# A change to a kernel

A Trainium2 kernel in Tile for eight cores. Each change is traced through the code before it is run; then its result is given, and at the end why.

## The inputs

From the reference program:

~~~python
D_MODEL = 1024
BATCH = 1
SEQ = 2048
DEPTH = 1
ATTN_HEADS = 8
KV_HEADS = 2
Q_PER_KV = ATTN_HEADS // KV_HEADS
HEAD_DIM = 64
D_ATTN = ATTN_HEADS * HEAD_DIM
D_KV = KV_HEADS * HEAD_DIM
WINDOW = 128
BLOCK = 128
NUM_BUCKETS = 32
MAX_DISTANCE = 128
D_SSM = 512
SSM_GROUP = 16
N_SSM_GROUPS = D_SSM // SSM_GROUP
SSM_STATE = 64
N_DIRS = 2
N_BRANCHES = 2
EPS = 1e-6
NEG_INF = -1e30
D_IN = D_ATTN + 2 * D_KV + D_ATTN + 2 * D_SSM + N_BRANCHES * D_MODEL
SPLITS = (D_ATTN,
          D_ATTN + D_KV,
          D_ATTN + 2 * D_KV,
          2 * D_ATTN + 2 * D_KV,
          2 * D_ATTN + 2 * D_KV + D_SSM,
          2 * D_ATTN + 2 * D_KV + 2 * D_SSM)
kernel_name = "hybrid_gated_swa_s5_block"
_drawn_inputs = setup_float32
def setup_float32(seed: int = 0) -> dict:
    key = jax.random.key(0)
    ks = jax.random.split(key, 24)
    nrm = lambda k, shape, scale: jax.random.normal(k, shape, jnp.float32) * scale
    L, G, P, C = DEPTH, N_SSM_GROUPS, SSM_STATE, SSM_GROUP
    a_im_init = math.pi * jnp.arange(P, dtype=jnp.float32)
    return {
        "x": nrm(ks[0], (BATCH, SEQ, D_MODEL), 1.0),
        "norm_gain": 1.0 + nrm(ks[1], (L, D_MODEL), 0.02),
        "w_in": nrm(ks[2], (L, D_MODEL, D_IN), D_MODEL ** -0.5),
        "b_gate": nrm(ks[3], (L, N_BRANCHES * D_MODEL), 0.02),
        "attn_sink": nrm(ks[4], (L, ATTN_HEADS), 0.5),
        "rel_bias_table": nrm(ks[5], (NUM_BUCKETS, ATTN_HEADS), 0.5),
        "ssm_a_re": -0.5 + nrm(ks[6], (L, N_DIRS, G, P), 0.01),
        "ssm_a_im": a_im_init + nrm(ks[7], (L, N_DIRS, G, P), 0.01),
        "ssm_log_dt": jax.random.uniform(ks[8], (L, N_DIRS, G), jnp.float32,
                                         math.log(1e-3), math.log(1e-1)),
        "ssm_b_re": nrm(ks[9], (L, N_DIRS, G, P, C), (2 * C) ** -0.5),
        "ssm_b_im": nrm(ks[10], (L, N_DIRS, G, P, C), (2 * C) ** -0.5),
        "ssm_c_re": nrm(ks[11], (L, N_DIRS, G, C, P), (2 * P) ** -0.5),
        "ssm_c_im": nrm(ks[12], (L, N_DIRS, G, C, P), (2 * P) ** -0.5),
        "ssm_d": nrm(ks[13], (L, D_SSM), 1.0),
        "w_glu": nrm(ks[14], (L, D_SSM, D_SSM), D_SSM ** -0.5),
        "b_glu": nrm(ks[15], (L, D_SSM), 0.02),
        "w_branch_attn": nrm(ks[16], (L, D_ATTN, D_MODEL), D_ATTN ** -0.5),
        "w_branch_ssm": nrm(ks[17], (L, D_SSM, D_MODEL), D_SSM ** -0.5),
        "w_out": nrm(ks[18], (L, D_MODEL, D_MODEL), D_MODEL ** -0.5),
        "final_norm_gain": 1.0 + nrm(ks[19], (D_MODEL,), 0.02),
    }
def setup_float32(seed=0):
    import zlib
    import numpy as np
    out = dict(_drawn_inputs(seed))
    spreads = {}
    factors = {'norm_gain': 8.0,
     'b_gate': 21.74,
     'attn_sink': 8.0,
     'rel_bias_table': 3.25,
     'ssm_a_re': 64.0,
     'ssm_a_im': 46.2,
     'ssm_log_dt': 46.528,
     'ssm_b_re': 64.0,
     'ssm_b_im': 64.0,
     'ssm_c_re': 64.0,
     'ssm_c_im': 63.936,
     'b_glu': 40.097,
     'final_norm_gain': 8.044}
    for name, (base, spread) in spreads.items():
        noise = np.random.default_rng([zlib.crc32(name.encode()), seed]).standard_normal(out[name].shape)
        drawn = base * np.exp(spread * noise) if base else spread * noise
        out[name] = __import__('jax').numpy.asarray(drawn.astype(out[name].dtype))
    for name, factor in factors.items():
        out[name] = (out[name] * factor).astype(out[name].dtype)
    return out
def setup_inputs():
    return {k: jnp.asarray(v).astype(jnp.bfloat16) for k, v in setup_float32(0).items()}
~~~

## The kernel

This version passes the check below. Parts that the changes do not touch are left out, as marked.

~~~python
import math
import numpy as np
import ml_dtypes
from concourse import mybir
import concourse.bass as bass
from concourse.libnrt import PhysicalAddress, get_dma_mask_from_physical
from concourse.replica_groups import logical_to_physical_core_id
BF = mybir.dt.bfloat16
F32 = mybir.dt.float32
FH = mybir.dt.float16
AF = mybir.ActivationFunctionType
OP = mybir.AluOpType
AX = mybir.AxisListType
S8 = ("core_a", "core_b", "hbm")
GROUPS = [list(range(8))]
PI = math.pi
MAGIC = 1.5 * 2.0 ** 23
TWO_PI_HI = 6.28125
TWO_PI_LO = 2 * math.pi - 6.28125
EPS = 1e-6
def input_shard_spec():
    return {}
def rev_last(ap):
    dims = [list(d) for d in ap.ap]
    step, n = dims[-1]
    dims[-1] = [-step, n]
    return bass.AP(ap.tensor, ap.offset + step * (n - 1), dims)
# ... lines 28 to 42 left out
class Arena:
    def __init__(self, pool, size):
        self.pool = pool
        self.unit = 32
        self.state = np.zeros(size // 32, np.int64)
        self.step = 0
        self.where = {}
        self.peak = 0
    def tile(self, name, shape, dt, size):
        n = (int(np.prod(shape[1:])) * size + 31) // 32
        best = None
        st = self.state
        busy = np.concatenate([[0], np.cumsum(st < 0)])
        for o in range(0, len(st) - n + 1):
            if busy[o + n] - busy[o]:
                continue
            if o and st[o - 1] == st[o] and best is not None:
                continue
            key = int(st[o:o + n].max())
            if best is None or key < best[0]:
                best = (key, o)
        assert best is not None, (name, n * 32, int((st >= 0).sum()) * 32)
        o = best[1]
        st[o:o + n] = -1
        self.where[name] = (o, n)
        self.peak = max(self.peak, int((st < 0).sum()) * 32)
        return self.pool.tile(shape, dt, name=name, offset=o * 32)
    def free(self, *names):
        self.step += 1
        for name in names:
            o, n = self.where.pop(name)
            self.state[o:o + n] = self.step
def kernel(tc, ins, outs):
    nc = tc.nc
    V, A, G, PE, SY = nc.vector, nc.scalar, nc.gpsimd, nc.tensor, nc.sync
# ... lines 78 to 94 left out
    with ExitStack() as es:
        SIZE = 153 * 1024
        P = es.enter_context(tc.sbuf_pool(name="arena", bufs=1))
        W = es.enter_context(tc.sbuf_pool(name="work", bufs=2))
        W4 = es.enter_context(tc.sbuf_pool(name="work4", bufs=4))
        ps = es.enter_context(tc.psum_pool(name="ps", bufs=6))
        pt = es.enter_context(tc.psum_pool(name="pt", bufs=2))
        DR = es.enter_context(tc.tile_pool(name="dr", bufs=1, space=bass.MemoryType.DRAM))
        es.enter_context(tc.manual_schedule())
        ar_ = Arena(P, SIZE)
        free = ar_.free
        def T(name, shape, dt=BF):
            return ar_.tile(name, shape, dt, 4 if dt == F32 else 2)
        def load_w(name, src, c0, c1, parts=2):
            a = src.shape[1]
            t_ = T(name, [128, a, c1 - c0])
            st = a // parts
            for i in range(parts):
                SY.dma_start(out=t_[:, st * i:st * i + st, :], in_=src[:, st * i:st * i + st, c0:c1])
            return t_
        def tt_(o, a, b, op, eng=V):
            eng.tensor_tensor(out=o, in0=a, in1=b, op=op)
# ... lines 117 to 121 left out
        A.dma_start(out=cst[:], in_=cst_c[:, :])
        ident, onehot, sel = cst[:, 0:128], cst[0:33, 128:640], cst[:, 640:768]
        vrow = T("vrow", [24, 128])
        A.dma_start(out=vrow[0:8, :], in_=ins["norm_gain"][0].rearrange("(k p) -> k p", p=128))
        A.dma_start(out=vrow[8:24, :], in_=ins["b_gate"][0].rearrange("(k p) -> k p", p=128))
# ... lines 127 to 140 left out
        SY.dma_start(out=xh[:, 0:1, :], in_=x[bass.ds(((pid + 7) % 8) * 256 + 128, 128), :].rearrange("(t p) d -> p t d", p=128))
        SY.dma_start(out=xh[:, 1:2, :], in_=x[bass.ds(((pid + 1) % 8) * 256, 128), :].rearrange("(t p) d -> p t d", p=128))
# ... lines 143 to 149 left out
        SY.dma_start(out=iota[:], in_=iota_c[0].partition_broadcast(128))
        tab = T("tab", [33, 8])
        V.memset(tab[32:33, :], -1e30)
        SY.dma_start(out=tab[0:32, :], in_=ins["rel_bias_table"][:, :])
        wq = load_w("wq", w_in, 0, 512)
        sink = T("sink", [128, 8])
        SY.dma_start(out=sink[:], in_=ins["attn_sink"][0].partition_broadcast(128))
        edge = T("edge", [128, 256])
        SY.dma_start(out=edge[:], in_=edge_c[bass.ds(pid, 1), :].to_broadcast([128, 256]))
        bglu = T("bglu", [128, 512])
        V.memset(bglu[:].bitcast(F32), 0.0)
        SY.dma_start(out=bglu[0:1, :], in_=ins["b_glu"][:, :])
        wkv = load_w("wkv", w_in, 512, 768, 1)
        wza = load_w("wza", w_in, 768, 1280)
        warm = T("warm", [128, 512])
        V.memset(warm[:].bitcast(F32), 0.0)
        wps = ps.tile([128, 512], F32, name="wps", tag="mm")
        def keep_warm(n):
            for i in range(n):
                PE.matmul(wps[:], lhsT=warm[:, 0:128], rhs=warm[:], start=True, stop=True)
# ... lines 170 to 179 left out
        V.tensor_copy(out=ident16[:], in_=ident)
# ... lines 181 to 186 left out
        def n_sq(tt):
            if tt == 1:
                V.tensor_tensor_reduce(out=junk[:], in0=xtile[tt], in1=xtile[tt], scale=1.0 / 1024, scalar=EPS,
                                       op0=OP.mult, op1=OP.add, accum_out=ss[:, tt:tt + 1])
            else:
                A.activation(out=junk2[:], in_=xtile[tt], func=AF.Square, scale=1.0 / 32, accum_out=ss[:, tt:tt + 1])
        mhalf = T("mhalf", [128, 1], F32)
        V.memset(mhalf[:, 0:1], -0.5)
        def rpow(dst, src):
            G.tensor_tensor(out=dst, in0=src, in1=mhalf[:, 0:1], op=OP.pow)
        def n_rs(tt):
            if tt != 1:
                V.tensor_scalar(out=ss[:, tt:tt + 1], in0=ss[:, tt:tt + 1], scalar1=EPS, scalar2=None, op0=OP.add)
            rpow(rstd[:, tt:tt + 1], ss[:, tt:tt + 1])
        def n_xn(tt):
            xns[tt] = W.tile([128, 128], FH, name="xdg")
            V.tensor_scalar_mul(out=xns[tt][:], in0=ident16[:], scalar1=rstd[:, tt:tt + 1])
        def n_tp(tt):
            for k4 in range(2):
                tps[tt, k4] = pt.tile([128, 4, 128], F32, name="tp", tag="tp")
                for k in range(4):
                    kk = 512 * k4 + 128 * k
                    PE.matmul(tps[tt, k4][:, k, :], lhsT=xtile[tt][:, kk:kk + 128], rhs=xns[tt][:], start=True, stop=True)
        def n_ev(tt):
            gain = vec[:, 0:8]
            for k4 in range(2):
                ks = slice(4 * k4, 4 * k4 + 4)
                V.tensor_tensor(out=hT[:, ks, 128 * tt:128 * tt + 128], in0=tps[tt, k4][:],
                                in1=gain[:, ks].unsqueeze(2).to_broadcast([128, 4, 128]), op=OP.mult)
        OWN = slice(128, 384)
        def proj(dst_ps, w_t, cols, rhs_slice):
            for k in range(8):
                PE.matmul(dst_ps, lhsT=w_t[:, k, cols], rhs=hT[:, k, rhs_slice], start=(k == 0), stop=(k == 7))
        wu = T("wu", [128, 8, 512])
        def wu_perm(i, op):
            op(out=wu[:, 2 * i:2 * i + 2, :].rearrange("p k (r a c) -> p k r a c", r=8, a=4),
               in_=wu0[:, 2 * i:2 * i + 2, :].rearrange("p k (a r c) -> p k r a c", a=4, r=8))
        def sm(name, n=4):
            return T(name, [128, n], F32)
        TURN = 1.0 / (2 * PI)
        x1, f0, n0, r1, f1, n1, r16 = (sm(a) for a in ("x1", "f0", "n0", "r1", "f1", "n1", "r16t"))
        def frac(dst, src, tmp):
            V.tensor_scalar(out=tmp, in0=src, scalar1=MAGIC, scalar2=None, op0=OP.add)
            V.scalar_tensor_tensor(out=dst, in0=tmp, scalar=-MAGIC, in1=src, op0=OP.add, op1=OP.subtract)
        turns = T("turns", [128, 4, 145], F32)
        tmpn = T("tmpn", [128, 4, 145], F32)
# ... lines 233 to 236 left out
        def f_chain1():
            tt_(f0[:], ai, dt[:], OP.mult)
            tt_(x1[:], ar, dt[:], OP.mult)
            V.tensor_scalar(out=f0[:], in0=f0[:], scalar1=TURN, scalar2=None, op0=OP.mult)
            tt_(xt[:], x1[:].unsqueeze(2).to_broadcast([128, 4, 17]), b4(iota, 0, 17), OP.mult)
            A.activation(out=epw[:], in_=xt[:], func=AF.Exp)
            frac(r1[:], f0[:], n0[:])
        def f_chain2():
            V.tensor_scalar(out=f1[:], in0=r1[:], scalar1=16.0, scalar2=None, op0=OP.mult)
            frac(r16[:], f1[:], n1[:])
            tt_(turns[:, :, 0:17], r1[:].unsqueeze(2).to_broadcast([128, 4, 17]), b4(iota, 0, 17), OP.mult)
            tt_(turns[:, :, 17:145], r16[:].unsqueeze(2).to_broadcast([128, 4, 128]), b4(iota, 17, 145), OP.mult)
        def f_chain3():
            frac(turns[:], turns[:], tmpn[:])
        n_sq(1)
        n_sq(2)
        vps = pt.tile([128, 24], BF, name="vps", tag="tp")
        PE.transpose(vps[:], vrow[:], ident[0:24, 0:24])
        vec = T("vec", [128, 24], F32)
        V.tensor_copy(out=vec[:], in_=vps[:])
        gain = vec[:, 0:8]
        hb_gate = T("hb_gate", [128, 16], F32)
        V.tensor_scalar_mul(out=hb_gate[:], in0=vec[:, 8:24], scalar1=0.5)
        keep_warm(5)
        n_rs(1)
# ... lines 262 to 266 left out
        for i, nm in enumerate(("re", "im")):
            b_t = T("b_" + nm, [128, 4, 16])
            for g in range(2):
                eng, p_ = (G, gpid) if i * 2 + g < 3 else (SY, pid)
                src = ins["ssm_b_" + nm][0].rearrange("d (q g r) p c -> g p (d q) r c", q=2, g=2)[g][:, :, bass.ds(p_, 1), :]
                eng.dma_start(out=b_t[64 * g:64 * g + 64], in_=src.rearrange("p a r c -> p a (r c)"))
            braw.append(b_t)
        n_tp(1)
        n_xn(2)
        keep_warm(1)
        n_ev(1)
        n_tp(2)
        keep_warm(4)
        n_ev(2)
# ... lines 281 to 288 left out
        def u_ct(ct):
            up = ps.tile([128, 256], F32, name="up", tag="mm")
            proj(up[:], wu, slice(128 * ct, 128 * ct + 128), OWN)
            for hi in range(2):
                src = up[64 * hi:64 * hi + 64, :].rearrange("p (m j) -> p j m", j=4)
                (V.tensor_copy if hi == 0 or ct >= 2 else A.copy)(out=snd[:, 2 * ct + hi], in_=src)
        u_ct(0)
        vps2 = pt.tile([128, 10], BF, name="vps2", tag="tp")
        PE.transpose(vps2[:], vrow2[:], ident[0:10, 0:10])
        ldb = T("ldb", [4, 2, 64])
        V.tensor_copy(out=ldb[:], in_=ldt[:].unsqueeze(2).to_broadcast([4, 2, 64]))
        lps = pt.tile([128, 4], BF, name="lps", tag="tp")
        vec2 = T("vec2", [128, 10], F32)
        V.tensor_copy(out=vec2[:], in_=vps2[:])
        PE.transpose(lps[:], ldb[:].rearrange("a g p -> a (g p)"), ident[0:4, 0:4])
        dt = T("dt", [128, 4], F32)
        A.activation(out=dt[:], in_=lps[:], func=AF.Exp)
        ar, ai = vec2[:, 2:6], vec2[:, 6:10]
        f_chain1()
# ... lines 308 to 312 left out
        u_ct(1)
        n_rs(3)
        f_chain3()
        n_xn(3)
        u_ct(2)
        u_ct(3)
        tvp = ps.tile([8, 512], F32, name="tvp", tag="mm")
        PE.matmul(tvp[:], lhsT=tab[:], rhs=onehot, start=True, stop=True)
        tv = T("tv", [8, 512])
        V.tensor_copy(out=tv[:], in_=tvp[:])
        tvd = DR.tile([8, 512], BF, name="tvd")
        bias = T("bias", [128, 8, 384])
        base = tvd[:]
        cm_u = tc.collective(replica_groups=GROUPS, shared_outs=[ut[:]], sems=1)
        cc = cm_u.__enter__()
        (recv,) = cc.sems
        inc = 0
        for q in range(2):
            inc += cc.remote_dma_broadcast_einops(ut[:, q], snd[32 * q:32 * q + 32], remote_sem=recv,
                                                  rearrange="R c S j m -> S (j c) R m")
        cc.wait_inc(recv, inc, acquire=[ut[:]])
        cm_u.__exit__(None, None, None)
        n_tp(0)
        n_tp(3)
        sn = T("sn", [128, 4, 145], F32)
        cs = T("cs", [128, 4, 145], F32)
        SIN2 = 2 * PI * (1 - 2e-7)
        A.activation(out=cs[:], in_=turns[:], func=AF.Sin, scale=SIN2 / 2)
        A.activation(out=sn[:], in_=turns[:], func=AF.Sin, scale=SIN2)
        A.activation(out=cs[:], in_=cs[:], func=AF.Square, scale=math.sqrt(2.0))
        n_ev(0)
        n_ev(3)
        tt_(den[:], ar, ar, OP.mult)
        tt_(dtmp[:], ai, ai, OP.mult)
        tt_(den[:], den[:], dtmp[:], OP.add)
        V.tensor_scalar(out=nai[:], in0=ai, scalar1=-1.0, scalar2=None, op0=OP.mult)
        V.reciprocal(out=den[:], in_=den[:])
        diagd = T("diagd", [128, 2, 128])
        for q in range(2):
            V.tensor_scalar_mul(out=diagd[:, q, :], in0=ident, scalar1=vec2[:, q:q + 1])
        free("wu0", "wu", "xh", "vrow", "warm")
        SY.dma_start(out=tvd[:], in_=tv[:])
        SY.dma_start(out=bias[:], in_=bass.AP(base.tensor, base.offset, [[1, 128], [512, 8], [1, 384]]))
        wga = [load_w("wga0", w_in, 2304, 2816), load_w("wga1", w_in, 2816, 3328)]
        nsink = T("nsink", [128, 8], F32)
        V.tensor_scalar(out=nsink[:], in0=sink[:], scalar1=-1.0, scalar2=None, op0=OP.mult)
        qT = T("qT", [128, 4, 256], FH)
        KT = T("KT", [128, 2, 512], FH)
        Vt = T("Vt", [128, 4, 128], FH)
        def q_t(t):
            qp = ps.tile([128, 256], F32, name="qp", tag="mm")
            proj(qp[:], wq, slice(128 * t, 128 * t + 128), OWN)
            A.mul(out=qT[:, t, :].rearrange("p (b q) -> p b q", b=2), in_=rev_last(qp[:].rearrange("p (b q) -> p b q", b=2)), mul=0.125)
        def k_all():
            kp = ps.tile([128, 512], F32, name="kp", tag="mm")
            proj(kp[:], wkv, slice(0, 128), slice(0, 512))
            for g in range(2):
                for hi in range(2):
                    A.copy(out=KT[64 * hi:64 * hi + 64, g, :], in_=kp[64 * g:64 * g + 64, :])
        def v_all():
            vp = ps.tile([128, 4, 128], F32, name="vp", tag="mm")
            for tt in range(4):
                for k in range(8):
                    PE.matmul(vp[:, tt, :], lhsT=hT[:, k, 128 * tt:128 * tt + 128], rhs=wkv[:, k, 128:256], start=(k == 0), stop=(k == 7))
            A.copy(out=Vt[:], in_=vp[:])
        aT = T("aT", [128, 4, 256])
        sza = T("sza", [128, 4, 256])
        zas = {}
        def za_t(t):
            zp = ps.tile([128, 256], F32, name="zp", tag="mm")
            proj(zp[:], wza, slice(128 * t, 128 * t + 128), OWN)
            th_ = W.tile([128, 256], F32, name="th_", tag="th")
            A.activation(out=th_[:], in_=zp[:], func=AF.Tanh, scale=0.5)
            zas[t] = th_, zp
        def za_v(t):
            th_, zp = zas.pop(t)
            V.scalar_tensor_tensor(out=sza[:, t, :], in0=th_[:], scalar=1.0, in1=zp[:], op0=OP.add, op1=OP.mult)
        V.tensor_scalar(out=cs[:], in0=cs[:], scalar1=-1.0, scalar2=1.0, op0=OP.mult, op1=OP.add)
        pw = [T("pw_re", [128, 4, 17], F32), T("pw_im", [128, 4, 17], F32)]
        tt_(pw[0][:], epw[:], cs[:, :, 0:17], OP.mult)
        tt_(pw[1][:], epw[:], sn[:, :, 0:17], OP.mult)
        ctmp = [T(f"ctmp{i}", [128, 64], F32) for i in range(4)]
        def cmul(o_re, o_im, a_re, a_im, b_re, b_im, shape):
            n_ = int(np.prod(shape[1:]))
            t = [u[:, 0:n_] if len(shape) == 2 else u[:, 0:n_].rearrange("p (a b) -> p a b", a=shape[1]) for u in ctmp]
            tt_(t[0], a_re, b_re, OP.mult)
            tt_(t[1], a_im, b_im, OP.mult)
            tt_(t[2], a_re, b_im, OP.mult)
            tt_(t[3], a_im, b_re, OP.mult)
            tt_(o_re, t[0], t[1], OP.subtract)
            tt_(o_im, t[2], t[3], OP.add)
        pX = {}
        for d in range(2):
            dq = slice(2 * d, 2 * d + 2)
            for ri in range(2):
                t_ = T(f"pV{d}{ri}", [128, 2, 16, 16])
                lo = pw[ri][:, dq, 0:16]
                A.copy(out=t_[:], in_=(rev_last(lo) if d == 0 else lo).unsqueeze(3).to_broadcast([128, 2, 16, 16]))
                pX[0, d, ri] = t_
        for d in range(2):
            dq = slice(2 * d, 2 * d + 2)
            for ri in range(2):
                hi_ = pw[ri][:, dq, 1:17]
                pX[1, d, ri] = (hi_ if d == 0 else rev_last(hi_)).unsqueeze(3).to_broadcast([128, 2, 16, 16])
        q_t(0)
        q_t(1)
        Ct = []
        for ri in range(2):
            cps = pt.tile([128, 4, 16], BF, name="cps", tag="tp")
            for a in range(4):
                PE.transpose(cps[:, a, :], craw[ri][:, 2 * a:2 * a + 2, :].rearrange("c g p -> c (g p)"), ident[0:16, 0:16])
            c_ = T(f"Ct{ri}", [128, 4, 16])
            A.mul(out=c_[:], in_=cps[:], mul=1.0 if ri == 0 else -1.0)
            Ct.append(c_)
        q_t(2)
        q_t(3)
        V.tensor_scalar(out=nre[:], in0=pw[0][:, :, 1], scalar1=-1.0, scalar2=None, op0=OP.add)
        cf = [sm("cf_re"), sm("cf_im")]
        cmul(cf[0][:], cf[1][:], nre[:], pw[1][:, :, 1], ar, nai[:], [128, 4])
        tt_(cf[0][:], cf[0][:], den[:], OP.mult)
        tt_(cf[1][:], cf[1][:], den[:], OP.mult)
        bb = [T("bb_re", [128, 4, 16]), T("bb_im", [128, 4, 16])]
        bcf = lambda a: a[:].unsqueeze(2).to_broadcast([128, 4, 16])
        cmul(bb[0][:], bb[1][:], braw[0][:], braw[1][:], bcf(cf[0]), bcf(cf[1]), [128, 4, 16])
        for g in range(2):
            hp = slice(64 * g, 64 * g + 64)
            for ri in range(2):
                A.copy(out=CB[ri][hp, :, 16 * g:16 * g + 16], in_=Ct[ri][hp])
        k_all()
        v_all()
        rtb = [T("rtb_c", [128, 4, 128]), T("rtb_s", [128, 4, 128])]
        rdec = T("rdec", [128, 4, 128], F32)
        vtmp = [T(f"vtmp{i}", [128, 2, 16, 16]) for i in range(4)]
        ftmp = [T(f"ftmp{i}", [128, 2, 16, 16]) for i in range(4)]
        def outer(d, which, eng, tmp, c_, dst, so):
            dq = slice(2 * d, 2 * d + 2)
            bj = [pX[which, d, ri] if which else pX[which, d, ri][:] for ri in range(2)]
            bc_ = [a[:, dq].unsqueeze(2).to_broadcast([128, 2, 16, 16]) for a in c_]
            tt_(tmp[0][:], bj[0], bc_[0], OP.mult, eng)
            tt_(tmp[1][:], bj[1], bc_[1], OP.mult, eng)
            tt_(tmp[2][:], bj[0], bc_[1], OP.mult, eng)
            tt_(tmp[3][:], bj[1], bc_[0], OP.mult, eng)
            for g in range(2):
                hp = slice(64 * g, 64 * g + 64)
                tt_(dst(0, hp, g), tmp[0][hp], tmp[1][hp], OP.add if which else OP.subtract, eng)
                tt_(dst(1, hp, g), tmp[2][hp], tmp[3][hp], OP.subtract if which else OP.add, eng)
        def vdst(d):
            so = 0 if d == 0 else 3
            return lambda ri, hp, g: Vs[d, ri][hp, :, so:so + 16, 16 * g:16 * g + 16]
        def fdst(d):
            return lambda ri, hp, g: Fs[ri][hp, 2 * d:2 * d + 2, :, 16 * g:16 * g + 16]
        att = {}
        def a_sc(qb, g, t):
            if t == 0:
                att[qb, g] = dict(nm=W.tile([128, 4], F32, name="nm"), sums=W.tile([128, 4], F32, name="sums"),
                                  Pb=W.tile([128, 4, 384], FH, name="Pb"))
            s_ = att[qb, g]
            ec = slice(0, 128) if qb == 0 else slice(256, 384)
            h = 4 * g + t
            sc = ps.tile([128, 384], F32, name="sc", tag="mm")
            hp = slice(64 * (t % 2), 64 * (t % 2) + 64)
            PE.matmul(sc[:], lhsT=qT[hp, h // 2, 128 * qb:128 * qb + 128],
                      rhs=KT[hp, g, 128 * qb:128 * qb + 384], start=True, stop=False)
            PE.matmul(sc[:, ec], lhsT=sel[hp], rhs=edge[hp, 128 * qb:128 * qb + 128], start=False, stop=True)
            S_ = W4.tile([128, 384], F32, name="S_")
            s_[t] = S_
            V.tensor_tensor_reduce(out=S_[:], in0=sc[:], in1=bias[:, h, :], scale=-1.0, scalar=nsink[:, h:h + 1],
                                   op0=OP.add, op1=OP.min, accum_out=s_["nm"][:, t:t + 1])
        def a_exp(qb, g, t):
            s_ = att[qb, g]
            S_ = s_[t]
            A.activation(out=s_["Pb"][:, t, :], in_=S_[:], func=AF.Exp, bias=s_["nm"][:, t:t + 1], scale=-1.0, accum_out=s_["sums"][:, t:t + 1])
        def a_score(qb, g, t):
            a_sc(qb, g, t)
            a_exp(qb, g, t)
        def a_norm(qb, g):
            s_ = att[qb, g]
            es_ = W.tile([128, 4], F32, name="es_")
            tt_(es_[:], s_["nm"][:], sink[:, 4 * g:4 * g + 4], OP.add)
            A.activation(out=es_[:], in_=es_[:], func=AF.Exp)
            tt_(es_[:], es_[:], s_["sums"][:], OP.add)
            rd = W.tile([128, 4], F32, name="rd")
            V.reciprocal(out=rd[:], in_=es_[:])
            s_["dg"] = W.tile([128, 4, 128], FH, name="dg")
            for t in range(4):
                V.tensor_scalar(out=s_["dg"][:, t, :], in0=ident16[:], scalar1=rd[:, t:t + 1], scalar2=0.25, op0=OP.mult, op1=OP.mult)
        def a_pv(qb, g):
            s_ = att[qb, g]
            if g == 0:
                att[qb, "av"] = ps.tile([128, 512], F32, name="av", tag="mm")
            av = att[qb, "av"]
            PT = W.tile([128, 3, 512], FH, name="PT")
            for kb in range(3):
                tp = (ps if kb == 2 else pt).tile([128, 4, 128], F32, name="tpp", tag="mm" if kb == 2 else "tp")
                for t in range(4):
                    PE.matmul(tp[:, 2 * (t % 2) + t // 2, :], lhsT=s_["Pb"][:, t, 128 * kb:128 * kb + 128], rhs=s_["dg"][:, t, :], start=True, stop=True)
                (V.tensor_copy if kb == 1 and qb + g else A.copy)(out=PT[:, kb, :], in_=tp[:].rearrange("p a b -> p (a b)"))
            s_["PT"] = PT
        def a_pv2(qb, g):
            s_ = att[qb, g]
            av, PT = att[qb, "av"], s_["PT"]
            for kb in range(3):
                for hi in range(2):
                    PE.matmul(av[64 * hi:64 * hi + 64, 256 * g:256 * g + 256], lhsT=Vt[:, qb + kb, 64 * g:64 * g + 64],
                              rhs=PT[:, kb, 256 * hi:256 * hi + 256], start=(kb == 0), stop=(kb == 2))
            if g == 1:
                tt_(aT[:, :, 128 * qb:128 * qb + 128], rev_last(av[:].rearrange("p (t q) -> p t q", t=4)), sza[:, :, 128 * qb:128 * qb + 128], OP.mult)
        outer(0, 1, G, ftmp, Ct, fdst(0), 0)
        outer(0, 0, V, vtmp, bb, vdst(0), 0)
# ... lines 522 to 525 left out
        A.copy(out=rtb[0][:], in_=cs[:, :, 17:145])
        A.mul(out=rtb[1][:], in_=sn[:, :, 17:145], mul=-1.0)
        A.copy(out=rdec[:], in_=epw[:, :, 16:17].to_broadcast([128, 4, 128]))
        V.memset(rdec[:, :, 0:1], 0.0)
        free("b_re", "b_im", "c_re", "c_im", "iota", "ldb", "dt", "x1", "f0", "n0", "r1", "f1", "n1", "r16t",
             "turns", "tmpn", "xt", "epw", "sn", "cs", "pw_re", "pw_im", "nre", "den", "dtmp", "nai", "cf_re", "cf_im",
             "bb_re", "bb_im", "Ct0", "Ct1", *[f"pV{d}{r}" for d in range(2) for r in range(2)],
             *[f"ctmp{i}" for i in range(4)], *[f"vtmp{i}" for i in range(4)], *[f"ftmp{i}" for i in range(4)])
        tga = T("tga", [128, 8, 256])
        def ga_ct(ct):
            gp = ps.tile([128, 256], F32, name="gp", tag="mm")
            proj(gp[:], wga[ct // 4], slice(128 * (ct % 4), 128 * (ct % 4) + 128), OWN)
            A.activation(out=tga[:, ct, :], in_=gp[:], func=AF.Tanh, scale=0.5, bias=hb_gate[:, ct:ct + 1])
        Ms = T("Ms", [128, 2, 7, 128])
        Es = T("Es", [128, 2, 2, 2, 4, 128])
        mps = {}
        def m_part(q, lo, hi):
            mp = ps.tile([128, 4, 128], F32, name="mp", tag="mm")
# ... lines 544 to 558 left out
        def e_part(d, q):
            so = 0 if d == 0 else 3
            ep = pt.tile([128, 8, 128], BF, name="ep", tag="tp")
            for ri in range(2):
                for jh in range(4):
                    s = so + 4 * jh
                    PE.transpose(ep[:, 4 * ri + jh, :], Vs[d, ri][:, q, s:s + 4, :].rearrange("p a b -> p (a b)"), ident)
            (A.copy if q == 0 else V.tensor_copy)(out=Es[:, d, q].rearrange("p a b c -> p (a b) c"), in_=ep[:])
        e_part(0, 0)
        e_part(0, 1)
        za_v(0)
        za_v(1)
        e_part(1, 0)
        e_part(1, 1)
        for t in range(4):
            a_sc(0, 0, t)
        a_exp(0, 0, 0)
        wba_v = ins["w_branch_attn"][0].rearrange("(t p) n -> p t n", p=128)
        free("wkv", "wq", "tv", "snd", "vrow2", "ldt")
        wba = load_w("wba", wba_v, 0, 1024)
        uv = ut[:].rearrange("p q r m -> p q (r m)").rearrange("p q (k h) -> p q k h", h=4)
        Ssb = [T("Ssb_re", [128, 4, 128]), T("Ssb_im", [128, 4, 128])]
        for ri in range(2):
            sp = ps.tile([128, 4, 128], F32, name="sp", tag="mm")
# ... lines 583 to 586 left out
            A.copy(out=Ssb[ri][:, 0:2], in_=sp[:, 0:2])
            A.copy(out=Ssb[ri][:, 2:4], in_=rev_last(sp[:, 2:4]))
            a_exp(0, 0, 1 + ri)
        zt = [T(f"zt{i}", [128, 4, 128]) for i in range(4)]
# ... lines 591 to 594 left out
        tt_(zt[1][:], Ssb[1][:], rtb[1][:], OP.mult)
        tt_(zd[0][:], zt[0][:], zt[1][:], OP.add)
        V.tensor_tensor_scan(out=f(zs[0]), data0=f(rdec), data1=f(zd[0]), initial=0.0, op0=OP.mult, op1=OP.add)
        tt_(zt[2][:], Ssb[1][:], rtb[0][:], OP.mult)
        tt_(zt[3][:], Ssb[0][:], rtb[1][:], OP.mult)
        tt_(zd[1][:], zt[2][:], zt[3][:], OP.subtract)
        V.tensor_tensor_scan(out=f(zs[1]), data0=f(rdec), data1=f(zd[1]), initial=0.0, op0=OP.mult, op1=OP.add)
        tt_(zt[0][:], zs[0][:], rtb[0][:], OP.mult)
        tt_(zt[1][:], zs[1][:], rtb[1][:], OP.mult)
        tt_(Xs[0][:, :, 2:130], zt[0][:], zt[1][:], OP.subtract)
        tt_(zt[2][:], zs[0][:], rtb[1][:], OP.mult)
        tt_(zt[3][:], zs[1][:], rtb[0][:], OP.mult)
        tt_(Xs[1][:, :, 2:130], zt[2][:], zt[3][:], OP.add)
        a_exp(0, 0, 3)
        za_t(2)
        za_t(3)
        for q in range(2):
            m_part(q, -3, 1)
            m_part(q, 1, 4)
        a_norm(0, 0)
        za_v(2)
        za_v(3)
        free("vec2", "CB0", "CB1", "V00", "V01", "V10", "V11", "diagd")
        yps = []
        for q in range(2):
            yp = ps.tile([128, 512], F32, name="yp", tag="mm")
            yv = yp[:].rearrange("p (k h) -> p k h", h=4)
            for i, dl in enumerate((0, 1, -1, 2, -2, 3, -3)):
                so_, si = (slice(dl, 4), slice(0, 4 - dl)) if dl >= 0 else (slice(0, 4 + dl), slice(-dl, 4))
                PE.matmul(yv[:, :, so_], lhsT=Ms[:, q, dl + 3, :], rhs=uv[:, q, :, si], start=(i == 0), stop=False)
            yps.append((yp, yv))
        ga_ct(0)
        ga_ct(1)
        ga_ct(2)
        ysb = T("ysb", [128, 2, 8, 64])
        yT = T("yT", [128, 4, 4, 64])
        cm_y = tc.collective(replica_groups=GROUPS, shared_outs=[yT[:]], sems=1)
        cc = cm_y.__enter__()
        (recv,) = cc.sems
        inc = 0
        for q in range(2):
            yp, yv = yps[q]
            for ri in range(2):
                for d in range(2):
                    for jh in range(4):
                        xr = Xs[ri][:, 2 * d + q, 1:129]
                        if d == 1:
                            xr = rev_last(xr)
                        last = d == 1 and ri == 1 and jh == 3
                        PE.matmul(yv[:, :, jh], lhsT=Fs[ri][:, 2 * d + q, 4 * jh:4 * jh + 4, :].rearrange("p a b -> p (a b)"),
                                  rhs=xr, start=False, stop=last)
            A.activation(out=ysb[:, q].rearrange("p r m -> p (r m)"), in_=yp[:], func=AF.Gelu_apprx_tanh)
            for j in range(4):
                inc += cc.remote_dma_broadcast_einops(yT[:, 2 * q:2 * q + 2, j], ysb[32 * j:32 * j + 32, q], remote_sem=recv,
                                                      rearrange="R (h c) S m -> S (R c) h m", sizes=dict(h=2))
        cc.wait_inc(recv, inc, acquire=[yT[:]])
        cm_y.__exit__(None, None, None)
        free("Ssb_re", "Ssb_im", "zs0", "zs1", "zd0", "zd1", "X0", "X1", "F0", "F1", "Es", "Ms", "rtb_c", "rtb_s", "rdec",
             *[f"zt{i}" for i in range(4)])
        wzs = load_w("wzs", w_in, 1792, 2304)
        wgs = [load_w("wgs0", w_in, 3328, 3840)]
        wgs.append(load_w("wgs1", w_in, 3840, 4352))
        wglu = load_w("wglu", ins["w_glu"][0].rearrange("(t p) n -> p t n", p=128), 0, 512)
        wbs = load_w("wbs", ins["w_branch_ssm"][0].rearrange("(t p) n -> p t n", p=128), 0, 1024)
        mA = T("mA", [128, 8, 256])
        tgs = T("tgs", [128, 8, 256])
        szs = T("szs", [128, 4, 256])
        def zs_e(e):
            zp = ps.tile([128, 256], F32, name="zp2", tag="mm")
            proj(zp[:], wzs, slice(128 * e, 128 * e + 128), OWN)
            th_ = W.tile([128, 256], F32, name="th_", tag="th")
            A.activation(out=th_[:], in_=zp[:], func=AF.Tanh, scale=0.5)
            V.scalar_tensor_tensor(out=szs[:, e, :].rearrange("p (j m) -> p m j", j=4),
                                   in0=th_[:].rearrange("p (m j) -> p m j", j=4), scalar=1.0,
                                   in1=zp[:].rearrange("p (m j) -> p m j", j=4), op0=OP.add, op1=OP.mult)
        def gs_ct(ct):
            gp = ps.tile([128, 256], F32, name="gp2", tag="mm")
            proj(gp[:], wgs[ct // 4], slice(128 * (ct % 4), 128 * (ct % 4) + 128), OWN)
            A.activation(out=tgs[:, ct, :], in_=gp[:], func=AF.Tanh, scale=0.5, bias=hb_gate[:, 8 + ct:9 + ct])
        def mA_c(tt, c4):
            ap_ = ps.tile([128, 4, 128], F32, name="ap_", tag="mm")
            ts = slice(128 * tt, 128 * tt + 128)
            for ci in range(4):
                ct = 4 * c4 + ci
                for t in range(4):
                    PE.matmul(ap_[:, ci, :], lhsT=wba[:, t, 128 * ct:128 * ct + 128], rhs=aT[:, t, ts], start=(t == 0), stop=(t == 3))
            cs4 = slice(4 * c4, 4 * c4 + 4)
            V.scalar_tensor_tensor(out=mA[:, cs4, ts], in0=tga[:, cs4, ts], scalar=1.0, in1=ap_[:], op0=OP.add, op1=OP.mult)
        a_pv(0, 0)
        a_score(0, 1, 0)
        a_score(0, 1, 1)
        ga_ct(3)
        a_pv2(0, 0)
        a_score(0, 1, 2)
        a_score(0, 1, 3)
        ga_ct(4)
        a_norm(0, 1)
        a_score(1, 0, 0)
        a_score(1, 0, 1)
        ga_ct(5)
        ga_ct(6)
        a_pv(0, 1)
        ga_ct(7)
        a_score(1, 0, 2)
        a_score(1, 0, 3)
        a_pv2(0, 1)
        zs_e(0)
        a_norm(1, 0)
        a_score(1, 1, 0)
        a_score(1, 1, 1)
        zs_e(1)
        zs_e(2)
        a_pv(1, 0)
        zs_e(3)
        a_score(1, 1, 2)
        a_score(1, 1, 3)
        a_pv2(1, 0)
        gs_ct(0)
        a_norm(1, 1)
        gs_ct(1)
        gs_ct(2)
        gs_ct(3)
        a_pv(1, 1)
        gs_ct(4)
        a_pv2(1, 1)
        free("bias", "KT", "Vt", "qT", "sza", "wza", "wzs", "wga0", "wga1")
        wout_v = ins["w_out"][0].rearrange("(k p) n -> p k n", p=128)
        wout = [load_w(f"wout{i}", wout_v, 512 * i, 512 * i + 512) for i in range(2)]
        fgain = T("fgain", [128, 1024])
        SY.dma_start(out=fgain[:], in_=ins["final_norm_gain"][:].partition_broadcast(128))
        for ct in range(5, 8):
            gs_ct(ct)
        V.tensor_scalar(out=tgs[:], in0=tgs[:], scalar1=0.125, scalar2=0.125, op0=OP.mult, op1=OP.add)
        ov = out[0].rearrange("(r t p) d -> t p r d", r=8, t=2)
        szv = szs[:].rearrange("p e (j m) -> p e j m", j=4)
        sTs, mgs = {}, {}
        def glu(tt):
            ms = slice(32 * tt, 32 * tt + 32)
            lp = ps.tile([128, 4, 4, 32], F32, name="lp", tag="mm")
            for e in range(4):
                for k in range(4):
                    PE.matmul(lp[:, e], lhsT=wglu[:, k, 128 * e:128 * e + 128], rhs=yT[:, k, :, ms], start=(k == 0), stop=False)
                PE.matmul(lp[:, e].rearrange("p j m -> p (j m)"), lhsT=bglu[:, 128 * e:128 * e + 128], rhs=sel, start=False, stop=True)
            tl = W.tile([128, 4, 4, 32], BF, name="tl")
            A.activation(out=tl[:], in_=lp[:], func=AF.Tanh, scale=0.5)
            y2 = W.tile([128, 4, 4, 32], BF, name="y2")
            V.scalar_tensor_tensor(out=y2[:], in0=tl[:], scalar=1.0, in1=yT[:, :, :, ms], op0=OP.add, op1=OP.mult)
            sTs[tt] = W.tile([128, 4, 4, 32], BF, name="sT")
            V.tensor_tensor(out=sTs[tt][:], in0=y2[:], in1=szv[:, :, :, ms], op=OP.mult)
        def branch(tt, c4):
            if c4 == 0:
                mgs[tt] = W.tile([128, 8, 128], BF, name="mg")
            mg, sT = mgs[tt], sTs[tt]
            bp = ps.tile([128, 4, 128], F32, name="bp", tag="mm")
            for ci in range(4):
                ct = 4 * c4 + ci
                for k in range(4):
                    PE.matmul(bp[:, ci, :], lhsT=wbs[:, k, 128 * ct:128 * ct + 128], rhs=sT[:, k].rearrange("p j m -> p (j m)"), start=(k == 0), stop=(k == 3))
            mb = W.tile([128, 4, 128], BF, name="mb")
            cs4 = slice(4 * c4, 4 * c4 + 4)
            ts = slice(128 * tt, 128 * tt + 128)
            V.tensor_tensor(out=mb[:].rearrange("p c (m j) -> p c m j", j=4),
                            in0=tgs[:, cs4, ts].rearrange("p c (m j) -> p c m j", j=4),
                            in1=bp[:].rearrange("p c (j m) -> p c m j", j=4), op=OP.mult)
            tt_(mg[:, cs4, :], mb[:], mA[:, cs4, ts], OP.add)
        free("wgs0", "wgs1")
        evs = {}
        for tt in range(2):
            for i in range(4):
                evs[tt, i] = T(f"ev{tt}{i}", [128, 8, 256])
        cm_o = tc.collective(replica_groups=GROUPS, shared_outs=[e_[:] for e_ in evs.values()], sems=6)
        cc = cm_o.__enter__()
        xrs, s2s, xgs = {}, {}, {}
        def o_mm(tt, hf):
            if hf == 0:
                xrs[tt] = W.tile([128, 1024], F32, name="xr")
                s2s[tt] = W.tile([128, 4], F32, name="s2")
                xgs[tt] = W.tile([128, 1024], F32, name="xg")
            hs = slice(512 * hf, 512 * hf + 512)
            op_ = ps.tile([128, 512], F32, name="op_", tag="mm")
            for k in range(8):
                PE.matmul(op_[:], lhsT=mgs[tt][:, k, :], rhs=wout[hf][:, k, :], start=(k == 0), stop=(k == 7))
            V.tensor_tensor(out=xrs[tt][:, hs], in0=op_[:], in1=xo[:, tt, hs], op=OP.add)
            A.activation(out=junk[:, hs], in_=xrs[tt][:, hs], func=AF.Square, scale=1.0 / 32, accum_out=s2s[tt][:, hf:hf + 1])
            V.tensor_tensor(out=xgs[tt][:, hs], in0=xrs[tt][:, hs], in1=fgain[:, hs], op=OP.mult)
        def o_fin(tt):
            s2 = s2s[tt]
            V.scalar_tensor_tensor(out=s2[:, 2:3], in0=s2[:, 0:1], scalar=EPS, in1=s2[:, 1:2], op0=OP.add, op1=OP.add)
            rpow(s2[:, 3:4], s2[:, 2:3])
            ob = W.tile([128, 1024], BF, name="ob")
            V.tensor_scalar_mul(out=ob[:, 0:640], in0=xgs[tt][:, 0:640], scalar1=s2[:, 3:4])
            A.mul(out=ob[:, 640:1024], in_=xgs[tt][:, 640:1024], mul=s2[:, 3:4])
            for arm in tc.SwitchCoreId([mybir.EngineType.Pool, mybir.EngineType.SP], n=512):
                me = arm.logical % 8
                to_phys = logical_to_physical_core_id(arm.logical - me, arm.node_id_4)
                pa = PhysicalAddress.from_phys(to_phys, node_id=arm.node_id_4)
                masks = [get_dma_mask_from_physical(logical_to_physical_core_id(arm.logical - me + r, arm.node_id_4), to_phys)
                         for r in range(8)]
                full = sum(m.bit_count() for m in masks)
                for i in range(4):
                    sem = cc.sems[i // 2] if tt == 0 else cc.sems[2 + i]
                    cc.remote_dma(evs[tt, i][:, me, :], ob[:, 256 * i:256 * i + 256], remote_sem=sem,
                                  pid=pa.pnc, routing_id=pa.rid, dma_engine_mask=masks[me])
                if me == 0:
                    for i in range(4):
                        if tt == 0 and i % 2 == 0:
                            cc.wait_inc(cc.sems[i // 2], 2 * full, acquire=[evs[tt, i][:], evs[tt, i + 1][:]])
                        if tt == 1:
                            cc.wait_inc(cc.sems[2 + i], full, acquire=[evs[tt, i][:]])
                        SY.dma_start(out=ov[tt][:, :, 256 * i:256 * i + 256], in_=evs[tt, i][:])
        glu(0)
        mA_c(0, 0)
        mA_c(0, 1)
        branch(0, 0)
        branch(0, 1)
        mA_c(1, 0)
        glu(1)
        o_mm(0, 0)
        mA_c(1, 1)
        branch(1, 0)
        branch(1, 1)
        o_mm(0, 1)
        o_mm(1, 0)
        o_fin(0)
        o_mm(1, 1)
        o_fin(1)
        cm_o.__exit__(None, None, None)
~~~

## The check

Each version is built for the chip and then run in the instruction-level simulator with its race detector on. The run must end, and the outputs must be finite and agree with the reference within bounds. A version can fail by a data race, a semaphore race, a deadlock, NaN or inf, wrong values, a read of memory that it has not written, or a refusal by the build. The simulator fills memory that was never written with NaN and refuses most reads of bytes that still belong to an earlier tile. Tile gives a tile its slot at its first write; tiles of one tag take their slots in the order in which the code first writes them, while other ready work may be reordered; a deadlock over slots is found when the kernel is built.

## Change 1, to the kernel above

~~~diff
--- before.py
+++ after.py
@@ -316,6 +316,13 @@
         n_xn(3)
         u_ct(2)
         u_ct(3)
+        qT = T("qT", [128, 4, 256], FH)
+        KT = T("KT", [128, 2, 512], FH)
+        Vt = T("Vt", [128, 4, 128], FH)
+        def q_t(t):
+            qp = ps.tile([128, 256], F32, name="qp", tag="mm")
+            proj(qp[:], wq, slice(128 * t, 128 * t + 128), OWN)
+            A.mul(out=qT[:, t, :].rearrange("p (b q) -> p b q", b=2), in_=rev_last(qp[:].rearrange("p (b q) -> p b q", b=2)), mul=0.125)
         tvp = ps.tile([8, 512], F32, name="tvp", tag="mm")
         PE.matmul(tvp[:], lhsT=tab[:], rhs=onehot, start=True, stop=True)
         tv = T("tv", [8, 512])
@@ -333,7 +340,6 @@
         cc.wait_inc(recv, inc, acquire=[ut[:]])
         cm_u.__exit__(None, None, None)
         n_tp(0)
-        n_tp(3)
         sn = T("sn", [128, 4, 145], F32)
         cs = T("cs", [128, 4, 145], F32)
         SIN2 = 2 * PI * (1 - 2e-7)
@@ -341,6 +347,11 @@
         A.activation(out=sn[:], in_=turns[:], func=AF.Sin, scale=SIN2)
         A.activation(out=cs[:], in_=cs[:], func=AF.Square, scale=math.sqrt(2.0))
         n_ev(0)
+        q_t(0)
+        q_t(1)
+        q_t(2)
+        n_tp(3)
+        q_t(3)
         n_ev(3)
         tt_(den[:], ar, ar, OP.mult)
         tt_(dtmp[:], ai, ai, OP.mult)
@@ -356,13 +367,6 @@
         wga = [load_w("wga0", w_in, 2304, 2816), load_w("wga1", w_in, 2816, 3328)]
         nsink = T("nsink", [128, 8], F32)
         V.tensor_scalar(out=nsink[:], in0=sink[:], scalar1=-1.0, scalar2=None, op0=OP.mult)
-        qT = T("qT", [128, 4, 256], FH)
-        KT = T("KT", [128, 2, 512], FH)
-        Vt = T("Vt", [128, 4, 128], FH)
-        def q_t(t):
-            qp = ps.tile([128, 256], F32, name="qp", tag="mm")
-            proj(qp[:], wq, slice(128 * t, 128 * t + 128), OWN)
-            A.mul(out=qT[:, t, :].rearrange("p (b q) -> p b q", b=2), in_=rev_last(qp[:].rearrange("p (b q) -> p b q", b=2)), mul=0.125)
         def k_all():
             kp = ps.tile([128, 512], F32, name="kp", tag="mm")
             proj(kp[:], wkv, slice(0, 128), slice(0, 512))
@@ -414,8 +418,7 @@
             for ri in range(2):
                 hi_ = pw[ri][:, dq, 1:17]
                 pX[1, d, ri] = (hi_ if d == 0 else rev_last(hi_)).unsqueeze(3).to_broadcast([128, 2, 16, 16])
-        q_t(0)
-        q_t(1)
+        k_all()
         Ct = []
         for ri in range(2):
             cps = pt.tile([128, 4, 16], BF, name="cps", tag="tp")
@@ -424,8 +427,7 @@
             c_ = T(f"Ct{ri}", [128, 4, 16])
             A.mul(out=c_[:], in_=cps[:], mul=1.0 if ri == 0 else -1.0)
             Ct.append(c_)
-        q_t(2)
-        q_t(3)
+        v_all()
         V.tensor_scalar(out=nre[:], in0=pw[0][:, :, 1], scalar1=-1.0, scalar2=None, op0=OP.add)
         cf = [sm("cf_re"), sm("cf_im")]
         cmul(cf[0][:], cf[1][:], nre[:], pw[1][:, :, 1], ar, nai[:], [128, 4])
@@ -438,8 +440,6 @@
             hp = slice(64 * g, 64 * g + 64)
             for ri in range(2):
                 A.copy(out=CB[ri][hp, :, 16 * g:16 * g + 16], in_=Ct[ri][hp])
-        k_all()
-        v_all()
         rtb = [T("rtb_c", [128, 4, 128]), T("rtb_s", [128, 4, 128])]
         rdec = T("rdec", [128, 4, 128], F32)
         vtmp = [T(f"vtmp{i}", [128, 2, 16, 16]) for i in range(4)]
@@ -568,6 +568,7 @@
         e_part(0, 1)
         za_v(0)
         za_v(1)
+        ga_ct(0)
         e_part(1, 0)
         e_part(1, 1)
         for t in range(4):
@@ -623,9 +624,9 @@
                 so_, si = (slice(dl, 4), slice(0, 4 - dl)) if dl >= 0 else (slice(0, 4 + dl), slice(-dl, 4))
                 PE.matmul(yv[:, :, so_], lhsT=Ms[:, q, dl + 3, :], rhs=uv[:, q, :, si], start=(i == 0), stop=False)
             yps.append((yp, yv))
-        ga_ct(0)
         ga_ct(1)
         ga_ct(2)
+        ga_ct(3)
         ysb = T("ysb", [128, 2, 8, 64])
         yT = T("yT", [128, 4, 4, 64])
         cm_y = tc.collective(replica_groups=GROUPS, shared_outs=[yT[:]], sems=1)
@@ -680,54 +681,9 @@
                     PE.matmul(ap_[:, ci, :], lhsT=wba[:, t, 128 * ct:128 * ct + 128], rhs=aT[:, t, ts], start=(t == 0), stop=(t == 3))
             cs4 = slice(4 * c4, 4 * c4 + 4)
             V.scalar_tensor_tensor(out=mA[:, cs4, ts], in0=tga[:, cs4, ts], scalar=1.0, in1=ap_[:], op0=OP.add, op1=OP.mult)
-        a_pv(0, 0)
-        a_score(0, 1, 0)
-        a_score(0, 1, 1)
-        ga_ct(3)
-        a_pv2(0, 0)
-        a_score(0, 1, 2)
-        a_score(0, 1, 3)
-        ga_ct(4)
-        a_norm(0, 1)
-        a_score(1, 0, 0)
-        a_score(1, 0, 1)
-        ga_ct(5)
-        ga_ct(6)
-        a_pv(0, 1)
-        ga_ct(7)
-        a_score(1, 0, 2)
-        a_score(1, 0, 3)
-        a_pv2(0, 1)
-        zs_e(0)
-        a_norm(1, 0)
-        a_score(1, 1, 0)
-        a_score(1, 1, 1)
-        zs_e(1)
-        zs_e(2)
-        a_pv(1, 0)
-        zs_e(3)
-        a_score(1, 1, 2)
-        a_score(1, 1, 3)
-        a_pv2(1, 0)
-        gs_ct(0)
-        a_norm(1, 1)
-        gs_ct(1)
-        gs_ct(2)
-        gs_ct(3)
-        a_pv(1, 1)
-        gs_ct(4)
-        a_pv2(1, 1)
-        free("bias", "KT", "Vt", "qT", "sza", "wza", "wzs", "wga0", "wga1")
-        wout_v = ins["w_out"][0].rearrange("(k p) n -> p k n", p=128)
-        wout = [load_w(f"wout{i}", wout_v, 512 * i, 512 * i + 512) for i in range(2)]
-        fgain = T("fgain", [128, 1024])
-        SY.dma_start(out=fgain[:], in_=ins["final_norm_gain"][:].partition_broadcast(128))
-        for ct in range(5, 8):
-            gs_ct(ct)
-        V.tensor_scalar(out=tgs[:], in0=tgs[:], scalar1=0.125, scalar2=0.125, op0=OP.mult, op1=OP.add)
         ov = out[0].rearrange("(r t p) d -> t p r d", r=8, t=2)
         szv = szs[:].rearrange("p e (j m) -> p e j m", j=4)
-        sTs, mgs = {}, {}
+        sTs, mgs, mbs = {}, {}, {}
         def glu(tt):
             ms = slice(32 * tt, 32 * tt + 32)
             lp = ps.tile([128, 4, 4, 32], F32, name="lp", tag="mm")
@@ -740,11 +696,11 @@
             y2 = W.tile([128, 4, 4, 32], BF, name="y2")
             V.scalar_tensor_tensor(out=y2[:], in0=tl[:], scalar=1.0, in1=yT[:, :, :, ms], op0=OP.add, op1=OP.mult)
             sTs[tt] = W.tile([128, 4, 4, 32], BF, name="sT")
-            V.tensor_tensor(out=sTs[tt][:], in0=y2[:], in1=szv[:, :, :, ms], op=OP.mult)
+            V.scalar_tensor_tensor(out=sTs[tt][:], in0=y2[:], scalar=0.125, in1=szv[:, :, :, ms], op0=OP.mult, op1=OP.mult)
         def branch(tt, c4):
             if c4 == 0:
                 mgs[tt] = W.tile([128, 8, 128], BF, name="mg")
-            mg, sT = mgs[tt], sTs[tt]
+            sT = sTs[tt]
             bp = ps.tile([128, 4, 128], F32, name="bp", tag="mm")
             for ci in range(4):
                 ct = 4 * c4 + ci
@@ -753,17 +709,14 @@
             mb = W.tile([128, 4, 128], BF, name="mb")
             cs4 = slice(4 * c4, 4 * c4 + 4)
             ts = slice(128 * tt, 128 * tt + 128)
-            V.tensor_tensor(out=mb[:].rearrange("p c (m j) -> p c m j", j=4),
-                            in0=tgs[:, cs4, ts].rearrange("p c (m j) -> p c m j", j=4),
-                            in1=bp[:].rearrange("p c (j m) -> p c m j", j=4), op=OP.mult)
-            tt_(mg[:, cs4, :], mb[:], mA[:, cs4, ts], OP.add)
-        free("wgs0", "wgs1")
-        evs = {}
-        for tt in range(2):
-            for i in range(4):
-                evs[tt, i] = T(f"ev{tt}{i}", [128, 8, 256])
-        cm_o = tc.collective(replica_groups=GROUPS, shared_outs=[e_[:] for e_ in evs.values()], sems=6)
-        cc = cm_o.__enter__()
+            V.scalar_tensor_tensor(out=mb[:].rearrange("p c (m j) -> p c m j", j=4),
+                                   in0=tgs[:, cs4, ts].rearrange("p c (m j) -> p c m j", j=4), scalar=1.0,
+                                   in1=bp[:].rearrange("p c (j m) -> p c m j", j=4), op0=OP.add, op1=OP.mult)
+            mbs[tt, c4] = mb
+        def merge(tt, c4):
+            cs4 = slice(4 * c4, 4 * c4 + 4)
+            ts = slice(128 * tt, 128 * tt + 128)
+            tt_(mgs[tt][:, cs4, :], mbs[tt, c4][:], mA[:, cs4, ts], OP.add)
         xrs, s2s, xgs = {}, {}, {}
         def o_mm(tt, hf):
             if hf == 0:
@@ -802,20 +755,75 @@
                         if tt == 1:
                             cc.wait_inc(cc.sems[2 + i], full, acquire=[evs[tt, i][:]])
                         SY.dma_start(out=ov[tt][:, :, 256 * i:256 * i + 256], in_=evs[tt, i][:])
-        glu(0)
+        a_pv(0, 0)
+        a_score(0, 1, 0)
+        a_score(0, 1, 1)
+        ga_ct(4)
+        a_pv2(0, 0)
+        a_score(0, 1, 2)
+        a_score(0, 1, 3)
+        ga_ct(5)
+        ga_ct(6)
+        a_norm(0, 1)
+        ga_ct(7)
+        zs_e(0)
+        a_pv(0, 1)
+        zs_e(1)
+        a_score(1, 0, 0)
+        a_pv2(0, 1)
+        zs_e(2)
+        a_score(1, 0, 1)
+        zs_e(3)
+        free("wza", "wzs", "wga0", "wga1")
+        wout_v = ins["w_out"][0].rearrange("(k p) n -> p k n", p=128)
+        wout = [load_w(f"wout{i}", wout_v, 512 * i, 512 * i + 512) for i in range(2)]
+        fgain = T("fgain", [128, 1024])
+        SY.dma_start(out=fgain[:], in_=ins["final_norm_gain"][:].partition_broadcast(128))
         mA_c(0, 0)
         mA_c(0, 1)
+        gs_ct(0)
+        a_score(1, 0, 2)
+        gs_ct(1)
+        a_score(1, 0, 3)
+        gs_ct(2)
+        glu(0)
+        gs_ct(3)
+        a_norm(1, 0)
+        gs_ct(4)
         branch(0, 0)
+        merge(0, 0)
+        gs_ct(5)
+        a_pv(1, 0)
+        gs_ct(6)
+        gs_ct(7)
         branch(0, 1)
-        mA_c(1, 0)
+        merge(0, 1)
+        a_pv2(1, 0)
+        free("wgs0", "wgs1")
+        evs = {}
+        for tt in range(2):
+            for i in range(4):
+                evs[tt, i] = T(f"ev{tt}{i}", [128, 8, 256])
+        cm_o = tc.collective(replica_groups=GROUPS, shared_outs=[e_[:] for e_ in evs.values()], sems=6)
+        cc = cm_o.__enter__()
+        a_score(1, 1, 0)
+        a_score(1, 1, 1)
         glu(1)
         o_mm(0, 0)
+        a_score(1, 1, 2)
+        a_score(1, 1, 3)
+        o_mm(0, 1)
+        a_norm(1, 1)
+        o_fin(0)
+        branch(1, 0)
+        a_pv(1, 1)
+        branch(1, 1)
+        a_pv2(1, 1)
+        mA_c(1, 0)
+        merge(1, 0)
         mA_c(1, 1)
-        branch(1, 0)
-        branch(1, 1)
-        o_mm(0, 1)
+        merge(1, 1)
         o_mm(1, 0)
-        o_fin(0)
         o_mm(1, 1)
         o_fin(1)
         cm_o.__exit__(None, None, None)
~~~

### Trace

1. Hunks, in order.
- `qT`, `KT`, `Vt` (2048 + 2048 + 1024 bytes a partition) and `q_t` move ahead of `tvp`.
- `n_tp(3)` moves after `n_ev(0)`. The `q_t` calls interleave there (tags "mm", "tp").
- `k_all()` and `v_all()` replace the old `q_t` calls around `Ct`.
- `ga_ct(0)` goes between `za_v(1)` and `e_part(1, 0)`; `ga_ct(3)` now follows `ga_ct(2)`.
- The attention block, the `wout`/`fgain` loads and the in-place scaling of `tgs` are cut from their old place.
- `glu` multiplies by 0.125. `branch` adds 1.0 to `tgs` and stores `mbs`; new `merge` writes `mg`.
- `evs` and `cm_o` are entered later, and a new interleaved schedule ends the kernel. `bias`, `KT`, `Vt`, `qT` and `sza` are no longer freed.

2. Early queries. `q_t(t)` reads `hT[:, k, 128:384]`. `n_ev(tt)` writes columns 128*tt to 128*tt+127, so OWN is exactly tt = 1 and 2. `n_ev(1)` and `n_ev(2)` stand far above. tt = 0 and 3 are halo columns, so q before `n_ev(3)` reads no unwritten byte. `wq` is loaded above and freed only after `e_part(1, 1)`. `proj` and `rev_last` are defined earlier.

3. Does `n_tp(3)` still find its operands and slots? It needs `xns[3]`, from tag "xdg" with two buffers. `n_xn(3)` is above, and no printed line after it makes another `xdg`. `n_tp(0)` takes two "tp" banks; `n_ev(0)` reads both. `n_tp(3)` then writes two "tp" tiles after those reads are issued on VectorE, which wait for nothing on PE behind them. `n_ev(3)` follows. Each `qp` in "mm" is drained by the `A.mul` issued with it. The ScalarE work ahead is two Sin activations on `turns`, written by `f_chain3()` above, and a Square on `cs`. No cycle.

4. `k_all` reads `hT` 0:512, all four blocks; `v_all` does too. Both now stand after `n_ev(3)`, and both functions are defined before `pX`. `wkv` is still live. `KT` and `Vt` names exist from the moved lines. `kp` and `vp` drain by `A.copy`. Their first readers, `a_sc(0, 0, t)` and `a_pv2(0, 0)`, come much later.

5. Arena. The early tiles add 5120 bytes before `free("wu0", ...)`. The exact sum cannot be formed, since some tiles are declared in left-out lines, but the printed ones there (8192 each for `wq`, `wza`, `wu`, 4096 for `wkv`, and so on) leave wide room under 156672, and the free then returns `wu`.
The late point matters more, since five tiles (6144 + 2048 + 1024 + 2048 + 2048 = 13312) stay live. At the `evs`, printed tiles are: `wout` 16384, `evs` 32768, `wba` 8192, `wbs` 8192, `wglu` 4096, `mA`, `tgs`, `tga` 12288, `yT`, `ysb`, `szs`, `ut`, `aT` about 10240, `fgain` 2048, the 13312, plus `hT`, `xo`, `junk` and small constants of some 20 to 25 KiB. That is near 130 KiB, well over 5 KiB below the limit. Each `ev` needs only 4096 contiguous, and `wgs0`/`wgs1` alone return 16384.

6. Are freed tiles read later? "wza": `za_t(2)`, `za_t(3)` are earlier. "wzs": `zs_e(3)` directly precedes the free. "wga0", "wga1": `ga_ct(7)` precedes `zs_e(0)`. "wgs0", "wgs1": `gs_ct(7)` precedes `branch(0, 1)`, ahead of the free. Every ct from 0 to 7 of `ga_ct` occurs once: 0; 1, 2, 3; 4; 5, 6; 7. `gs_ct` 0 to 7 likewise.

7. Reads moved earlier. `mA_c(0, c4)` reads `aT[:, t, 0:128]`, written by `a_pv2(0, 1)`, which stands before `zs_e(2)`; and `tga`, complete at `ga_ct(7)`. `glu(0)` reads `szs`, complete at `zs_e(3)`, and `yT`, acquired in `cm_y`. `branch(0, 0)` reads `tgs` ct 0 to 3; `gs_ct(3)` is issued before it. `branch(0, 1)` reads ct 4 to 7; `gs_ct(7)` is directly before. `mA_c(1, c4)` follows `a_pv2(1, 1)`. `merge(1, 0)` and `merge(1, 1)` each follow their `mA_c`. `o_mm(0, 0)` reads `mgs[0]` in all eight k; both `merge(0, *)` precede it.

8. Does removing the `tgs` scaling change values? Before: mb = (0.125 t + 0.125) · W(sT). Now sT carries 0.125 and mb = (t + 1) · W(sT). The same product; 0.125 is a power of two, and one rounding of `tgs` disappears. Operands: `scalar_tensor_tensor` with `bp` as the only PSUM input, which the Trainium skill's PSUM page allows (at most one), output bf16 in SBUF. Shapes are partition plus three free dims, as `y2` already has. `sT` has two SBUF tensors starting at partition 0, so the quadrant warning does not bite.

9. Could two-buffer tags deadlock? "mb": (0,0) is consumed by `merge(0, 0)` and (0,1) by `merge(0, 1)`; then (1,0) and (1,1) are both live until the last merges: two buffers, two tiles. "mg": first written in `merge`, two in all. "sT": two. "nm", "sums", "Pb": (1,0) starts after `a_pv(0, 1)`, (1,1) after `a_pv(1, 0)`, so the second previous holder's readers are always issued. "dg" and "PT" follow the same order. "S_" has four and each score is followed by its exp. "xr", "s2", "xg", "ob": two each.

10. PSUM "mm", six banks. `av` for qb = 1 is held from `a_pv2(1, 0)` to `a_pv2(1, 1)`, across `glu(1)`, `o_mm(0, *)`, `branch(1, *)`. All the others (`sc`, `lp`, `op_`, `bp`, `tpp`) are drained by an instruction issued with their producer, so one long hold leaves five. In the y phase `yps` hold two and `ga_ct(1..3)` pass through the rest. At `ga_ct(0)` the two `zp` are already read by `za_v(0)`, `za_v(1)`; the `za_t(0)`, `za_t(1)` calls are in left-out lines. In `av`, g = 1's `start=True` clears bits of its bank quadrants, but g = 0's group has stopped, and its data remain: the skill's PSUM page says bits, not data, are cleared.

11. Collective. `evs` and `cc` are closures of `o_fin`, both bound before `o_fin(0)`. Semaphores: tt = 0 uses 0 and 1, with 2·full per pair; tt = 1 uses 2 to 5, full each; the loops are unchanged. Does core 0's wait in `o_fin(0)`, now before `branch(1, 0)`, close a cycle? The peers' sends for tt = 0 depend on their own `o_mm(0, *)` and on `evs` being ready, not on core 0's tt = 1. After it, Pool has only `rpow` and the sends of `o_fin(1)`, and SP only output copies; all weight loads precede. No cycle.

12. Weighing: no fault was found on a printed line. The riskiest new access is `branch(0, 1)` on `tgs` ct 4 to 7, closed by `gs_ct(7)` directly before it; next is the arena with five tiles kept, closed by the total in step 5. What remains is unseen declarations and fragmentation. The forecast is a pass.

Verdict before the run: it passes the check (chance of passing: 88 in 100).

### Result

The version was refused by the build.

~~~text
AssertionError: scalar_tensor_tensor: in1 lowers to [[512, 128], [128, 4], [1, 32], [32, 4]], which has 3 free dimensions of more than one element; the compiler back end takes at most two besides the partition dimension (contiguous dimensions merge: slice or rearrange the operand so that they do, or issue one scalar_tensor_tensor per outer index) (the compiler back end: "ScalarTensorTensor instruction requires 2D or 3D inputs")
~~~

## Trying a fix

The message refuses `in1` of a `scalar_tensor_tensor` because it keeps three free dimensions where the back end takes two. The pattern is that of `bp` in `branch`. `bp` is `[128, 4, 128]`, so c steps 128 over 4. The view `p c (j m) -> p c m j` then has m stepping 1 over 32 and j stepping 32 over 4, which is the printed list. No neighbours merge: m would need step 128 to merge with j, and c would need step 32 to merge with m. `out` and `in0` do merge, to one and two dimensions. The change replaced a `tensor_tensor` that took this view. Step 8 excused it by `y2`, but there k and j of `yT` merge (256 = 4 · 64). The new `sT` line merges likewise through `szv`, and `zs_e` has only two dimensions. A repair has to remove c from the operand while keeping the addition of 1.0. One instruction per `ci`, after the matmuls, does so without changing any layout.

~~~diff
--- before.py
+++ after.py
@@ -710,7 +710,8 @@
             cs4 = slice(4 * c4, 4 * c4 + 4)
             ts = slice(128 * tt, 128 * tt + 128)
-            V.scalar_tensor_tensor(out=mb[:].rearrange("p c (m j) -> p c m j", j=4),
-                                   in0=tgs[:, cs4, ts].rearrange("p c (m j) -> p c m j", j=4), scalar=1.0,
-                                   in1=bp[:].rearrange("p c (j m) -> p c m j", j=4), op0=OP.add, op1=OP.mult)
+            for ci in range(4):
+                V.scalar_tensor_tensor(out=mb[:, ci, :].rearrange("p (m j) -> p m j", j=4),
+                                       in0=tgs[:, 4 * c4 + ci, ts].rearrange("p (m j) -> p m j", j=4), scalar=1.0,
+                                       in1=bp[:, ci, :].rearrange("p (j m) -> p m j", j=4), op0=OP.add, op1=OP.mult)
             mbs[tt, c4] = mb
         def merge(tt, c4):
~~~

Each of the four instructions now has `in1` as m step 1 over 32 and j step 32 over 4, two free dimensions, and together they write all 512 elements of `mb`. No tile, bank or byte is added, and the matmuls into `bp` all stand before the first read. The refusal may have hidden a fault in the new schedule or in the arena, whose total rests partly on left-out lines. The slot orders recounted for "mm", "mb" and "Pb" close, so a pass is likelier. Chance of passing: 84 in 100.

The patched version passed the check.

The pass confirms that four `scalar_tensor_tensor` instructions with two-dimensional `in1` build and give right values, and that the arena and new schedule hold in this check; the patched version was not run on a chip. The patch cures the fault. It keeps every part of the change and gives up only the single instruction: each `branch` call now issues four, and `cs4` there is unused. No other printed `scalar_tensor_tensor` needs mending. The fix text says that a repair has to remove c from the operand, but that is one way among several: the old `tensor_tensor` took this view, so adding 1.0 to `tgs` in an instruction of its own and keeping the `tensor_tensor` should build too. That was not run.

## Why change 1 failed

A `scalar_tensor_tensor` operand may keep at most two free dimensions of more than one element after contiguous ones merge. The rule comes from the build's message. Before the change the same view of `bp` stood in a `tensor_tensor`, which that build accepted; folding in the add of 1.0 changed the instruction and left the operand as it was.

On a chip. The build refuses this version, so no program exists and nothing reaches a chip.

The trace in hindsight. Step 8 reached the right instruction and passed it: "Shapes are partition plus three free dims, as `y2` already has." It counted the dimensions as written, took three as legal without checking, and leaned on a precedent whose operands merge.

Working out the steps of `bp` would have shown three that do not merge, unlike every printed `scalar_tensor_tensor` of the earlier code. `zs_e` needs two, while three stood in `tensor_tensor`s, such as the old one in `branch` and those in `outer` with their broadcast operands. That contrast was the clue; the number two itself is in the message.

Step 11 speaks of "core 0's wait in `o_fin(0)`". By default `cc.wait_inc` executes nothing; the later output copies, which read the acquired `evs`, wait for the count. The patched version keeps that order and ended without a deadlock.

To carry over. For any new `scalar_tensor_tensor`, also one that replaces a `tensor_tensor`, write out each operand's steps and counts, merge what is contiguous, and check that at most two free dimensions of more than one element remain; a precedent counts only after the same merging.
